# A change to a kernel

A Trainium2 kernel in raw Bass. Each change is traced through the code before it is run; then its result is given, and at the end why.

## The inputs

From the reference program:

~~~python
D_MODEL = 1024
BATCH = 1
SEQ = 256
DEPTH = 1
GRID_W = 64
CTX_LEN = 256
HEAD_DIM = 64
A_HEADS = 4
R_HEADS = 4
R_DK = 64
R_DV = 128
A_QK = A_HEADS * 2 * HEAD_DIM
A_V = A_HEADS * 2 * HEAD_DIM
R_QK = R_HEADS * R_DK
R_V = R_HEADS * R_DV
D_IN = 2 * A_QK + A_V + 2 * R_QK + 2 * R_V
D_MIX = A_V + R_V
Q_BLOCK = 128
RET_CHUNK = 128
ROPE_BASE = 10000.0
N_EXPERTS = 64
N_GROUPS = 8
TOPK_GROUPS = 4
TOP_K = 8
D_EXPERT = D_MODEL // 4
D_SHARED = D_MODEL // 4
ROUTED_SCALE = 2.5
MOE_BLOCK = 128
NORM_EPS = 1e-6
DEPTH_2 = 2
CHUNK = 64
N_EVEN = (DEPTH_2 + 1) // 2
N_ODD = DEPTH_2 // 2
DEEPNORM_ALPHA = (2.0 * DEPTH_2) ** 0.25
DEEPNORM_BETA = (8.0 * DEPTH_2) ** -0.25
D_FF = 2816
N_SUB = 3
LN_EPS = 1e-5
RMS_EPS = 1e-6
NEG_INF = -1e30
A_HEADS_2 = 8
A_HEAD_DIM = 64
A_WIDTH = A_HEADS_2 * A_HEAD_DIM
IDX_HEADS = 8
IDX_DIM = 64
TOPK_MAX = 256
SPARSE_Q_BLOCK = 32
B_HEADS = 4
B_HEAD_DIM = 128
B_WIDTH = B_HEADS * B_HEAD_DIM
CONV_K = 4
EVEN_IN = sum(EVEN_SIZES)
C_HEADS = 16
def setup_inputs(seed=0):
    out = dict(first_inputs(seed))
    for name, value in second_inputs(seed + 1).items():
        if name != "x":
            out[name + "_2"] = value
    return out
def setup_inputs(seed=0):
    import zlib
    import numpy as np
    out = dict(_drawn_inputs(seed))
    spreads = {}
    factors = {'lambda_k1': 8.0,
     'lambda_q2': 8.0,
     'mod_b_2': 3.779,
     'gdn_a_log_2': 8.0,
     'gdn_dt_bias_2': 2.959,
     'gdn_norm_g_2': 8.0,
     'mla_q_norm_g_2': 8.0,
     'mla_kv_norm_g_2': 8.0}
    for name, (base, spread) in spreads.items():
        noise = np.random.default_rng([zlib.crc32(name.encode()), seed]).standard_normal(out[name].shape)
        drawn = base * np.exp(spread * noise) if base else spread * noise
        out[name] = __import__('jax').numpy.asarray(drawn.astype(out[name].dtype))
    for name, factor in factors.items():
        out[name] = (out[name] * factor).astype(out[name].dtype)
    return out
~~~

## The kernel

This version passes the check below. Parts that the changes do not touch are left out, as marked.

~~~python
import math
from contextlib import ExitStack
import numpy as np
import concourse.bass as bass
from concourse import mybir
P = 128
D = 1024
KT = D // P
T = 256
TT = T // P
HALF = 256
N_EXP = 64
# ... lines 13 to 22 left out
C_QK = 96
# ... lines 24 to 36 left out
CAP = 64
N_BASE = N_EXP // 2
N_OVER = 16
N_PAIRS = N_BASE + N_OVER
N_BLOCKS = 2 * N_OVER
CELLS = 5
IN_FLIGHT = 2
PACED = CELLS
LOOKAHEAD = 4
NOWHERE = 1.0e6
FIRST_MODS = 12
DECAY_AT = (2, 4, 6)
# ... lines 49 to 55 stand in the diff
    base, over = list(range(2, N_BASE // 2)), list(range(N_BASE // 2, N_PAIRS // 2))
    while base or over:
        out += over[:1] + base[:2]
        over, base = over[1:], base[2:]
    return out
HYB_COLS = [0, 256, 512, 768, 1536, 1792, 1024, 1280, 2120, 2376, 2632, 2888, 3144, 3400, 3664, 3920]
PAIRS = pair_order()
CHUNKS = chunk_order()
PARAMS = {}
_at = 0
for _name, _n in [("norm1_g", 8), ("norm2_g", 8), ("final_g", 8), ("c", 8), ("c_ctx", 8), ("c2", 8),
# ... lines 67 to 72 left out
def shape_constants():
    p = np.arange(P)
    ident = np.eye(P, dtype=np.float32)
    ones = np.ones((P, P), np.float32)
    t = np.arange(T)
    inv = (np.float32(10000.0) ** (-np.arange(16, dtype=np.float32) / np.float32(16))).astype(np.float32)
    d = p % 64
    axis, half, f = d // 32, (d % 32) // 16, d % 16
    pos = np.where(axis[:, None] == 0, (t // 64)[None, :], (t % 64)[None, :]).astype(np.float32)
    ang = (pos * inv[f][:, None]).astype(np.float32).astype(np.float64)
    cos, sin = np.cos(ang).astype(np.float32), np.sin(ang).astype(np.float32)
    swap = np.zeros((P, P), np.float32)
# ... lines 85 to 89 left out
    always = np.concatenate([ident, ones, cos, sin, swap], axis=1)
    i = np.arange(T)[None, :]
    fwd, bwd = [], []
    for kt in range(2):
# ... lines 94 to 96 left out
    for kt in range(2):
# ... lines 98 to 102 left out
    dist = np.concatenate(fwd + bwd, axis=1).astype(np.float32)
    dirs = np.concatenate(mf + mb, axis=1).astype(np.float32)
# ... lines 105 to 110 left out
    chunk = np.concatenate(levels + [ii >= jj, ii > jj], axis=1).astype(np.float32)
    rot = np.zeros((P, C_QK + 1), np.float32)
    for q in range(16):
        rot[64 + 16 + q, 64 + q] = -1.0
        rot[64 + q, 64 + 16 + q] = 1.0
        rot[64 + q, C_QK] = inv[q]
        rot[80 + q, C_QK] = inv[q]
    heads = np.zeros((4, 4 * P), np.float32)
    for h in range(4):
        heads[h, h * P:(h + 1) * P] = 1.0
    tok = np.arange(T)
    before = np.concatenate([(kt * P + p)[:, None] < tok[None, :] for kt in range(2)], axis=1).astype(np.float32)
    wide = lambda row: np.broadcast_to(np.asarray(row, np.float32)[None, :], (P, len(row)))
    own = np.stack([8 * p, 8 * (P + p), p + 1, P + p + 1], axis=1).astype(np.float32)
    rows = np.zeros((P, P), np.float32)
    rows[0:N_EXP] = p[0:N_EXP, None] * P + p[None, :] + 1
    moe = np.concatenate([wide(np.arange(1, CAP + 1)), own, wide(CAP * np.arange(N_BLOCKS)), wide(np.arange(N_BLOCKS)),
                          rows], axis=1).astype(np.float32)
    return {"k_before": before, "k_moe": moe, "k_heads": heads, "k_always": always, "k_dist": dist, "k_dirs": dirs, "k_chunk": chunk, "k_rot": rot}
def build(nc, A, out, h2_rows, moe_rows):
    F32 = mybir.dt.float32
    I32 = mybir.dt.int32
    ALU = mybir.AluOpType
    ACT = mybir.ActivationFunctionType
    AX = mybir.AxisListType.X
    ctx = ExitStack()
    with ctx:
        sems = {}
        def S(name):
            if name not in sems:
                sems[name] = ctx.enter_context(nc.semaphore(name))
            return sems[name]
# ... lines 143 to 153 left out
        GW = sb("expert_weight", [P, 2, T])
        RR = sb("rinv", [P, 2 * T])
        MEAN = sb("mean", [P, T])
        K0 = sb("always", [P, 896])
# ... lines 158 to 167 left out
        IDX = sb("moe_index", [P, N_PAIRS, 2], I32)
        EIDX = sb("moe_expert_rows", [P, N_BLOCKS], I32)
        WS = sb("moe_slot_weight", [P, N_PAIRS])
        PS = ctx.enter_context(nc.psum_tensor("ps", [P, 8, 512], F32))
        IDN, ONES = K0[:, 0:128], K0[:, 128:256]
# ... lines 173 to 193 left out
        uses = {}
        def take(name, bank, full=None, free=None):
# ... lines 196 to 213 left out
        def plan(name, bank, full=None, free=None):
            return settle(take(name, bank, full, free))
# ... lines 216 to 222 left out
        for n in range(8):
            load(A["ada_early"][n], SLOT, ("ada_slot_done", n // 2 + 1))
# ... lines 225 to 233 left out
        for n in range(12):
# ... lines 235 to 240 left out
            load(A["w_in"][n], SLOT, rel)
# ... lines 242 to 264 left out
                load(w[n], SLOT, u.full)
        plan_out("wout", A["w_out"])
        plan("ms_second", 0)
        plan("router", 1, free=("router_sigmoid", 1))
        for n in range(4):
            plan(f"h2t{n}", 3 + n)
        plan("sh_gate", 2, free=("hidden_ready", 1))
        plan("sh_up", 0, free=("hidden_ready", 1))
        plan("rank", 1)
        for n in range(4):
            plan(f"sh_y{n}", 3 + n, full=("units_down", 1))
# ... lines 276 to 281 stand in the diff
            plan(f"mx{i}b", 1)
            plan(f"mg{i}", 2 + i % 2)
# ... lines 284 to 289 stand in the diff
        OVER_AT = [i for i in range(N_PAIRS) if PAIRS[i] >= N_BASE]
        NEED = []
        for i in range(N_PAIRS + 1):
            if i in BASE_AT:
                NEED += [(BASE_AT.index(i), "up_a"), (BASE_AT.index(i), "up_b")]
            if i - 1 in BASE_AT:
                NEED.append((BASE_AT.index(i - 1), "down"))
        CELL = {part: n for n, part in enumerate(NEED)}
        def cell(q, part):
            b = 7 + 2 * ((CELL[q, part] + 1) % CELLS)
            return BIG[:, b:b + 2, :]
        def cell_read(n):
            q, part = NEED[n]
            return uses[f"my{BASE_AT[q]}b" if part == "down" else f"mg{BASE_AT[q]}"].full
        def cell_in(n):
            return (f"cell_in{n % CELLS}", 16 * (n // CELLS + 1))
        def back_in(tt, k):
            return (f"back_in{4 * tt + k // 2}", 16)
        posts_needed = {lp: CHUNKS.index(lp // 2) + 1 for lp in range(N_PAIRS)}
        ph = {}
        unit0 = 1
        ffns = 0
        def plan_units(tag, n, gate, up, down):
            nonlocal unit0, ffns
            q = Use()
            q.n, q.unit0, q.L0, q.sum0, q.down0 = n, unit0, len(loads), ffns * (n - 1 + FAST_CHUNKS), ffns * DOWN_CHUNKS
            q.turn0, q.made0 = 4 * ffns, ffns * (n - 1)
            for e in range(n):
                used = ("hidden_ready", unit0 + e + 1)
                a = 4 * (e % 2)
                if e == 0:
                    plan(f"{tag}_gate0", 0, free=used)
# ... lines 322 to 343 left out
        def plan_ffn(tag, l, s):
            plan_units(tag, FFN_UNITS, A["ffn_gate"][2 * l + s], A["ffn_up"][2 * l + s], A["ffn_down"][2 * l + s])
# ... lines 346 to 372 left out
        for n, kind in enumerate(hyb_slots):
# ... lines 374 to 376 left out
            load(A["hyb_in"][n], SLOT, u.full)
        def plan_attn(tag, heads):
            for h in range(heads):
# ... lines 380 to 418 left out
        plan_out("hout", A["hyb_w_out"])
# ... lines 420 to 425 left out
        for n, w in enumerate([256, 256, 160]):
            u = plan(f"ml{n}", n, free=("latent_copied", n + 1))
            load(A[f"mla_in{n}"], KT * w, u.full)
# ... lines 429 to 435 left out
        for n in range(4):
            load(A["mla_q_up"][n], 3 * 384, uses[f"mq{2 * n + 1}"].full)
# ... lines 438 to 443 left out
        for n in range(2):
            load(A["mla_kv_up"][n], 2 * 1024, uses[f"mv{2 * n + 1}"].full)
        plan_attn("mla", 16)
        plan_out("mout", A["mla_w_out"])
# ... lines 448 to 450 left out
        def wait(eng, pair):
            eng.wait_ge(S(pair[0]), pair[1])
        def slot_view(L, width, kt=KT):
# ... lines 454 to 468 left out
        EB = ar(7168, 4, T)
        SD = AXS.rearrange("p (s k) t -> p s k t", s=2)
        ATTM = HID[:, :, :, :].rearrange("p a b t -> p (a b) t")
        RETM = U_IN[:, 4:8, :]
        MSQ = ar(13568, KT, T)
        SEL4 = ar(17664, 4, P)
        DIST = SQ[:, :, :].rearrange("p (a k) t -> p a k t", a=2)
        ADROW = [buf[0:2, a].rearrange("p b t -> p (b t)") for buf in (SIL, HID) for a in range(2)]
        ROWS = ar(0, 2, 8, D)
        H2T = SQ[:, :, :].rearrange("p (t a) n -> p t (a n)", t=2)
# ... lines 479 to 484 stand in the diff
        SH_UP = BIG[:, 2:4, :].rearrange("p a n -> p (a n)").rearrange("p (k g n) -> p k g n", k=KT, g=2)
        SH_DOWN = BIG[:, 4, :].rearrange("p (k n) -> p k n", k=2)
        C_ROW = AACC[:, :, :].rearrange("p a n -> p (a n)")
        C2_EARLY = SIL[:, :, :, :].rearrange("p a b t -> p (a b t)")
        P1 = MEAN[:, 0:4 * N_PAIRS].rearrange("p (l t b) -> p l t b", t=2, b=2)
        DW = K0[:, 256:256 + 12 * N_PAIRS].rearrange("p (l t b c) -> p l t b c", t=2, b=2, c=3)
        OH = [GW[:, :, :].rearrange("p a t -> p (a t)").rearrange("p (q s) -> p q s", s=CAP),
              BC[:, :].rearrange("p (q s) -> p q s", s=CAP)]
        BEFORE = GW
        C_SLOT, C_ROW0, C_TOK, C_J64, C_J = MC[:, 0:64], MC[:, 64:66], MC[:, 66:68], MC[:, 68:100], MC[:, 100:132]
# ... lines 495 to 497 left out
        TAB = PS[:, 7, 0:6 * N_PAIRS].rearrange("p (l c) -> p l c", c=6)
# ... lines 499 to 532 left out
        VV = ar(10752, 2, D)
# ... lines 534 to 588 left out
        y_of = lambda kt: PS[:, 4 + kt // 2, (kt % 2) * T:(kt % 2 + 1) * T]
        pi32 = float(np.float32(math.pi))
# ... lines 591 to 594 left out
        def _(sp):
            for s in range(2):
                sp.dma_start(XS[:, s].rearrange("p k t -> p (k t)"), A["streams"][s]).then_inc(S("streams_in"), 16)
            sp.dma_start(K0[:, :], A["k_always"][:, :]).then_inc(S("always_in"), 16)
            def fetch(L):
                view, n = loads[L]
                if L >= SLOTS:
                    wait(sp, released[L - SLOTS])
                sp.dma_start(WR[:, L % SLOTS, 0:n], view).then_inc(S(f"weights_in{L % SLOTS}"), 16)
# ... lines 604 to 608 left out
            def shared(name, dst, slots):
                for slot in slots:
                    wait(sp, released[18 + slot])
                sp.dma_start(dst, A[name]).then_inc(S(f"{name}_in"), 16)
            def base(q, part, *free):
                n = CELL[q, part]
                if n >= CELLS:
                    wait(sp, cell_read(n - CELLS))
                for f in free:
                    wait(sp, f)
                if n >= PACED:
                    wait(sp, cell_in(n - IN_FLIGHT))
                if part == "down":
                    src = A["exp_down"][2 * q * P:(2 * q + 2) * P, :].rearrange("(e p) n -> p e n", e=2)
                else:
                    expert = 2 * q + (part == "up_b")
                    src = A["exp_up"][expert * P:(expert + 1) * P, :].rearrange("p (a n) -> p a n", a=2)
                sp.dma_start(cell(q, part), src).then_inc(S(cell_in(n)[0]), 16)
            shared("shared_up", BIG[:, 2:4, :].rearrange("p a n -> p (a n)"), (0, 1))
            base(0, "up_a", uses["do3"].full, ("ret_weights", 4))
            base(0, "up_b", uses["ro3"].full)
            base(1, "up_a", ("mix_ready", 1))
            base(1, "up_b")
            shared("shared_down", BIG[:, 4, :], (2,))
            base(0, "down", released[23])
            for n in range(4):
                wait(sp, uses[f"h2t{n}"].free)
            for tt in range(TT):
                sp.dma_start(h2_rows[tt * P:(tt + 1) * P, :], H2T[:, tt, :]).then_inc(S("h2_stored"), 16)
# ... lines 638 to 655 stand in the diff
            fetch_all(ph["ffn1"].L0, FFN_LOADS)
            fetch_all(ph["ffn2"].L0, FFN_LOADS)
            fetch_all(L_MLA, 3)
            fetch_all(L_QUP, 4)
            fetch_all(L_KVUP, 2)
            fetch_all(out_loads["mout"], 4)
            fetch_all(ph["ffn3"].L0, FFN_LOADS)
            for n in range(4):
                sp.wait_ge(S("result_ready"), 2 * n + 2)
                sp.dma_start(out[:, 2 * n:2 * n + 2, :], X[:, 2 * n:2 * n + 2, :]).then_inc(S("out_stored"), 16)
            sp.wait_ge(S("out_stored"), 16 * 4)
        @block.tensor
        def _(pe):
# ... lines 669 to 671 left out
            def open_bank(name):
                u = uses[name]
                if u.prev is not None:
                    wait(pe, u.prev.free)
                return PS[:, u.bank]
            def full(ins, name):
                ins.then_inc(S(uses[name].full[0]), 1)
# ... lines 679 to 696 left out
            for q in range(16):
                if q % 4 == 0:
                    pe.wait_ge(S("ada_row_copied"), q // 4 + 1)
                last = nc.tensor.transpose(b[:, 2 * q:2 * q + 2], ADROW[q // 4][:, (q % 4) * P:(q % 4 + 1) * P],
                                           IDN[0:2, 0:2])
# ... lines 702 to 744 left out
            def diff_scores(u):
# ... lines 746 to 748 left out
                for m in range(2):
                    b = PS[:, uses[f"ds{u}a"].bank + m]
                    full(mm(b[:, :], DQ[64 * m:64 * m + 64, h, qt * P:(qt + 1) * P], DK[64 * m:64 * m + 64, h, :],
                            start=True, stop=True), f"ds{u}" + "ab"[m])
# ... lines 753 to 759 left out
            def diff_turn(u):
                pe.wait_ge(S("diff_weights"), u + 1)
                b = open_bank(f"dt{u}")
                for kb in range(4):
                    last = nc.tensor.transpose(b[:, kb * P:(kb + 1) * P], PR[:, u % 2, 0, kb * P:(kb + 1) * P], IDN)
                full(last, f"dt{u}")
            def ret_scores(h):
# ... lines 767 to 769 left out
                for m in range(2):
# ... lines 771 to 775 left out
                    full(last, f"rs{h}" + "ab"[m])
# ... lines 777 to 860 left out
            for kt in range(KT):
# ... lines 862 to 864 left out
                for tt in range(TT):
# ... lines 866 to 868 left out
            for n in range(4):
                b = open_bank(f"h2t{n}")
                tt, half = n // 2, n % 2
                for q in range(4):
                    last = nc.tensor.transpose(b[:, q * P:(q + 1) * P], U_IN[:, 4 * half + q, tt * P:(tt + 1) * P], IDN)
# ... lines 874 to 887 left out
            for kt in range(TT):
# ... lines 889 to 898 left out
            def table(k):
                pe.wait_ge(S("onehot"), k + 1)
                for a in range(2):
                    lp = 2 * CHUNKS[k] + a
                    for tt in range(TT):
                        last = mm(TAB[:, lp, :], OH[k % 2][:, 4 * a + 2 * tt:4 * a + 2 * tt + 2, :],
# ... lines 905 to 911 left out
            for q, src in enumerate((ROUTE_G, ROUTE_D)):
                for tt in range(TT):
                    last = nc.tensor.transpose(b[0:N_EXP, q * T + tt * P:q * T + (tt + 1) * P], src[:, tt, :], IDN)
            full(last, "ov_a")
            b = open_bank("ov_b")
            for tt in range(TT):
                nc.tensor.transpose(b[0:N_EXP, tt * P:(tt + 1) * P], ROUTE_W[:, tt, :], IDN)
            for q, src in enumerate((OV_BEG, OV_END)):
                last = nc.tensor.transpose(b[0:N_EXP, T + q * P:T + (q + 1) * P], src, IDN)
            full(last, "ov_b")
            pe.wait_ge(S("routed"), CHOSEN)
            for q in range(3):
                for tt in range(TT):
                    mm(OVP[:, q, tt, :], OV_T[:, q, tt * P:(tt + 1) * P], OV_SEL, start=True, stop=True)
            full(mm(OVE, C_EROW, OV_SEL, start=True, stop=True), "ov_p")
            def gather_in(i):
                bs = [open_bank(f"mx{i}{x}") for x in "ab"]
                pe.wait_ge(S(f"rows_in{i % LOOKAHEAD}"), 16 * (i // LOOKAHEAD + 1))
                for k in range(KT):
                    last = nc.tensor.transpose(bs[k // 4][:, (k % 4) * P:(k % 4 + 1) * P], XG[i % LOOKAHEAD][:, k * P:(k + 1) * P], IDN)
                    if k % 4 == 3:
                        full(last, f"mx{i}{'ab'[k // 4]}")
            def gate_up(i):
                b = open_bank(f"mg{i}")
                for x in "ab":
# ... lines 937 to 952 left out
            def hidden_turn(i):
# ... lines 954 to 956 left out
                for m in range(2):
                    last = nc.tensor.transpose(b[:, m * P:(m + 1) * P], h[:, m, :], IDN)
                full(last, f"mh{i}")
            def down(i):
                bs = [open_bank(f"my{i}{y}") for y in "ab"]
# ... lines 962 to 971 left out
                for y in range(2):
# ... lines 973 to 976 left out
                    full(last, f"my{i}{'ab'[y]}")
            gather_in(0)
            for i in range(N_PAIRS):
                gate_up(i)
                if i:
                    hidden_turn(i - 1)
                if i + 1 < N_PAIRS:
                    gather_in(i + 1)
                if i:
                    down(i - 1)
                for k in (2 + 2 * i, 3 + 2 * i):
                    if k < len(CHUNKS):
                        if k % 2 == 0:
# ... lines 990 to 1007 stand in the diff
            def fast(banks, w, sums, turned, src, k0, half, sums_at, first=True, last=True):
                x, y = (PS[:, b, :] for b in banks)
                at = lambda z, r: z[:, r * P:(r + 1) * P]
                block = lambda i, j: w[:, j * half:(j + 1) * half, i * P:(i + 1) * P]
                tok = lambda j, t: src[:, k0 + j * half:k0 + (j + 1) * half, t * P:(t + 1) * P]
                terms = [(at(x, 0), block(0, 0), tok(0, 0)), (at(y, 0), block(0, 1), tok(1, 0)),
                         (at(y, 2), block(1, 1), turned[:, 3]), (at(x, 1), sums[:, 0], turned[:, 0]),
                         (at(x, 3), sums[:, 1], turned[:, 1]), (at(x, 2), sums[:, 2], turned[:, 2]),
                         (at(y, 1), sums[:, 3], tok(1, 1))]
                for n, (dst, a, b) in enumerate(terms):
# ... lines 1018 to 1023 left out
            def units(tag, phase, norm):
# ... lines 1025 to 1048 left out
                def down(p, c):
# ... lines 1050 to 1065 left out
                    else:
                        for kt in range(DOWN_KT[c]):
                            for m in range(2):
                                ins = mm(y_of(6 + m), w[:, kt, m * P:(m + 1) * P], HIDA[:, k0 + kt, :],
# ... lines 1070 to 1101 left out
            def indexer():
# ... lines 1103 to 1108 left out
                for tt in range(TT):
# ... lines 1110 to 1115 left out
                for n in range(8):
                    r = slice(64 * (n % 2), 64 * (n % 2) + 64)
                    b = open_bank(f"ix{n}")
                    for qt in range(TT):
# ... lines 1120 to 1155 left out
            def scores_of(tag, score):
                def scores(h):
                    b = open_bank(f"{tag}_s{h}")
                    for qt in range(TT):
# ... lines 1160 to 1163 left out
            def attention(tag, heads, scores, value, probs, att, beside=None, begun=False):
                k0 = {"dsa": 0, "mla": 8}[tag]
                def product(h):
# ... lines 1167 to 1170 left out
                    for kb in range(TT):
                        last = mm(o[:, (h % 2) * T:(h % 2 + 1) * T], value(h // 2, kb), att[:, h % 2, kb, :],
                                  start=kb == 0, stop=kb == TT - 1)
# ... lines 1174 to 1180 left out
                for h in range(heads):
                    if h + 2 < heads:
# ... lines 1183 to 1185 left out
                    for kb in range(TT):
                        for qt in range(TT):
                            last = nc.tensor.transpose(b[:, kb * T + qt * P:kb * T + (qt + 1) * P],
                                                       probs[:, h % 2, qt, kb * P:(kb + 1) * P], IDN)
# ... lines 1190 to 1194 left out
                product(heads - 1)
# ... lines 1196 to 1214 left out
            for n in range(2, BZ_AT):
                if n == 6:
                    indexer()
                if n == BZ_AT - 1:
# ... lines 1219 to 1222 left out
                    for tt in range(TT):
                        mm(b[0:4, tt * P:(tt + 1) * P], s_g[:, 4 * tt:4 * tt + 4], incl_, start=True, stop=True)
                    for tt in range(TT):
                        last = nc.tensor.transpose(b[0:4, T + tt * P:T + (tt + 1) * P], s_beta[:, 4 * tt:4 * tt + 4], IDN)
# ... lines 1227 to 1233 left out
            for tt in range(TT):
                last = nc.tensor.transpose(b[:, 4 * tt:4 * tt + 4], GRW[:, tt * P:(tt + 1) * P], IDN[0:4, 0:4])
# ... lines 1236 to 1250 left out
            def values_turned(n):
                b = open_bank(f"gd_v{n}")
                for m in range(4):
                    h, tt = 2 * n + m // 2, m % 2
                    last = nc.tensor.transpose(b[:, m * P:(m + 1) * P], QKV[:, 8 + h, tt * P:(tt + 1) * P], IDN)
                full(last, f"gd_v{n}")
            def keys_turned():
                b = open_bank("gd_k0")
                for h in range(4):
                    last = nc.tensor.transpose(b[:, h * P:(h + 1) * P], QKV[:, 4 + h, 0:P], IDN)
                full(last, "gd_k0")
            for n in range(2):
                pe.wait_ge(S("inv_masked"), n + 1)
                b = open_bank(f"gx0_{n}")
                for m in range(4):
                    last = nc.tensor.transpose(b[:, m * P:(m + 1) * P], GOFF[:, 4 * n + m, :], IDN)
# ... lines 1267 to 1378 left out
            for n in range(2):
# ... lines 1380 to 1390 left out
                for tt in range(TT):
# ... lines 1392 to 1409 left out
        def _(act):
# ... lines 1411 to 1413 left out
            def full(name):
                wait(act, uses[name].full)
                return PS[:, uses[name].bank]
            def freed(ins, name):
                ins.then_inc(S(uses[name].free[0]), 1)
            act.dma_start(COLS[:, :], A["cols"]).then_inc(S("cols_in"), 16)
# ... lines 1420 to 1433 left out
            act.dma_start(SQ[:, :, :].rearrange("p a t -> p (a t)"), A["k_dist"][:, :]).then_inc(S("router_in"), 16)
            act.dma_start(RW[:, :, :].rearrange("p k n -> p (k n)"), A["router"]).then_inc(S("router_in"), 16)
            act.dma_start(BEFORE[:, :, :].rearrange("p a n -> p (a n)"), A["k_before"][:, :]).then_inc(S("router_in"), 16)
            act.dma_start(MC[:, :], A["k_moe"][:, :]).then_inc(S("router_in"), 16)
# ... lines 1438 to 1463 left out
            def diff_exp(u):
# ... lines 1465 to 1467 left out
                for m in range(2):
                    b = full(f"ds{u}" + "ab"[m])
# ... lines 1470 to 1538 left out
            def y_copy(i):
                b = full(f"my{i}a")
                if i == 2:
                    act.wait_ge(S("h2_stored"), 32)
                if i >= 4:
                    act.wait_ge(S(f"y_out{i % 4}"), 16 * (i // 4))
                freed(go(YB[i % 4][:, 0:512], b, ACT.Copy), f"my{i}a")
            xt_copy(0)
            for i in range(N_PAIRS):
                silu(i)
                if i + 1 < N_PAIRS:
# ... lines 1550 to 1552 left out
            y_copy(N_PAIRS - 1)
# ... lines 1554 to 1592 left out
            def exps_of(tag, logits, probs):
                def exps(h):
# ... lines 1595 to 1597 left out
                    for qt in range(TT):
# ... lines 1599 to 1636 left out
            def attention(tag, heads, exps, att, beside=None, begun=False):
# ... lines 1638 to 1646 left out
                for h in range(heads):
# ... lines 1648 to 1654 left out
                    if h + 2 < heads:
# ... lines 1656 to 1660 left out
                pair_out(heads // 2 - 1)
# ... lines 1662 to 1718 left out
            for n in range(2):
# ... lines 1720 to 1724 left out
                for tt in range(TT):
# ... lines 1726 to 1732 left out
        def _(pool):
            def spread(dst, src, name):
                pool.dma_start(dst, src.to_broadcast([P] + list(src.shape[1:]))).then_inc(S(name), 16)
            pool.dma_start(SM[:, 0:80], A["spread_small"]).then_inc(S("spread_in"), 16)
            pool.dma_start(BC[:, 0:256], A["spread_lambda"]).then_inc(S("spread_in"), 16)
            pool.dma_start(POSC[:, :], A["position_cols"]).then_inc(S("spread_in"), 16)
            spread(POSI[:, :], A["positions_2"][0:1, :], "spread_in")
            pool.wait_ge(S("ada_slot_done"), 3)
            spread(C_ROW, A["c_row"], "c_row_in")
            def mod_load(key, src):
                slot, k = mod_at[key]
                if k:
                    pool.wait_ge(S(f"mod_used{slot}"), k)
                pool.dma_start(MR[:, slot, :], src).then_inc(S(f"mod_in{slot}"), 16)
            for a in range(ADA_LATE):
                mod_load(("ada", a), A["ada_late"][a])
                if a == 1:
                    pool.wait_ge(S("h_ready"), 2)
                    pool.dma_start(DIRS[:, :, :, :].rearrange("p a b t -> p (a b t)"), A["k_dirs"][:, :]).then_inc(
                        S("dirs_in"), 16)
                    spread(C2_EARLY, A["c2_row"], "dirs_in")
            for m in range(FIRST_MODS):
                mod_load(("first", m), A["mod_w"][0, m])
            def gather(i):
                lp = PAIRS[i]
                pool.wait_ge(S("posted"), posts_needed[lp])
                if i < LOOKAHEAD:
                    pool.wait_ge(S("h2_stored"), 32)
                    wait(pool, uses["ov_b" if i < 2 else "sh_up"].full)
                else:
                    wait(pool, uses[f"mx{i - LOOKAHEAD}b"].full)
                nc.gpsimd.indirect_dma_start(XG[i % LOOKAHEAD], None, h2_rows[:, :],
                                             bass.IndirectOffsetOnAxis(ap=IDX[:, lp, 1:2], axis=0),
                                             bounds_check=T - 1, oob_is_err=False).then_inc(S(f"rows_in{i % LOOKAHEAD}"), 16)
            def overflow(k, kind):
                dst, w = (OVER_UP, A["exp_up"]) if kind == "up" else (OVER_DOWN, A["exp_down"])
# ... lines 1769 to 1773 left out
                        for slot in (3, 4):
                            wait(pool, released[18 + slot])
                else:
                    o = OVER_AT[k - 1]
                    wait(pool, uses[f"mg{o}" if kind == "up" else f"my{o}b"].full)
                for e in range(2):
                    nc.gpsimd.indirect_dma_start(dst[e], None, w,
                                                 bass.IndirectOffsetOnAxis(ap=EIDX[:, 2 * k + e:2 * k + e + 1], axis=0),
                                                 bounds_check=N_EXP * P - 1, oob_is_err=False).then_inc(
                        S(f"over_{kind}"), 16)
            def scatter(i):
                wait(pool, uses[f"my{i}a"].free)
                wait(pool, uses[f"my{i}b"].free)
                nc.gpsimd.indirect_dma_start(moe_rows[:, :], bass.IndirectOffsetOnAxis(ap=IDX[:, PAIRS[i], 0:1], axis=0),
                                             YB[i % 4], None, bounds_check=8 * T - 1, oob_is_err=False).then_inc(
                    S(f"y_out{i % 4}"), 16)
            def mod_loads(tag, a0=0, z=None):
                l, j0, n = MODS[tag]
                for a in range(a0, z or n):
                    mod_load((tag, a), A["mod_w"][l, j0 + a])
            for i in range(LOOKAHEAD):
                gather(i)
            up_turn = {0: 0}
            down_turn = {1: 0}
            for k in range(1, N_OVER):
                up_turn[OVER_AT[k - 1] + 1] = k
                down_turn[OVER_AT[k - 1] + 2] = k
            for i in range(N_PAIRS):
                if i + LOOKAHEAD < N_PAIRS:
                    gather(i + LOOKAHEAD)
                if i in up_turn:
# ... lines 1805 to 1813 stand in the diff
            mod_loads("hyb", 0, 2)
            pool.wait_ge(S("u_ready"), 5)
            nc.gpsimd.memset(CIN[:, :, 0:3], 0.0).then_inc(S("pads_zero"), 1)
            pool.dma_start(IKW[:, :, :].rearrange("p k n -> p (k n)"), A["hyb_ikw"]).then_inc(S("tables_in"), 16)
            pool.dma_start(KCH, A["k_chunk"].rearrange("p (a n) -> p a n", a=9)).then_inc(S("tables_in"), 16)
            pool.dma_start(HSEL[0:4], A["k_heads"].rearrange("p (a n) -> p a n", a=4)).then_inc(S("tables_in"), 16)
            mod_loads("hyb", 2)
            pool.wait_ge(S("u_ready"), 12)
            for tag in ("ffn1", "ffn1_end", "ffn2", "ffn2_end"):
                mod_loads(tag)
            pool.wait_ge(S("u_ready"), 17)
            pool.dma_start(KROT, A["k_rot"][:, :]).then_inc(S("rot_in"), 16)
            mod_loads("mla")
        @block.vector
        def _(dve):
# ... lines 1829 to 1837 left out
            def full(name):
                wait(dve, uses[name].full)
                return PS[:, uses[name].bank]
            def freed(ins, name):
                tell(ins, *uses[name].free)
# ... lines 1843 to 1846 left out
            def ts_(out_, a, s1, op0, s2=None, op1=None):
                if op1 is None:
                    return V.tensor_scalar(out_, a, s1, None, op0)
                return V.tensor_scalar(out_, a, s1, s2, op0, op1)
            def stt(out_, a, s1, b, op0, op1):
                return V.scalar_tensor_tensor(out=out_, in0=a, scalar=s1, in1=b, op0=op0, op1=op1)
# ... lines 1853 to 1866 left out
            def log1p_exp(k):
# ... lines 1868 to 1873 left out
                for c in (15, 13, 11, 9, 7, 5, 3):
                    link(stt(t(5), t(5), 1.0 / c, t(4), AD, M))
                link(stt(t(6), t(5), 1.0, t(3), AD, M))
# ... lines 1877 to 1885 left out
            freed(ts_(RR[:, :], b, 1.0 / D, M, NORM_EPS, AD), "ms_first")
# ... lines 1887 to 1895 left out
            link(stt(MODE[:, 8:16, :], MODE[:, 8:16, :], 1.0, g, AD, M))
# ... lines 1897 to 1903 left out
            tell(stt(s_logg, t(6), -2.0, t(0), M, AD), "logg", 1)
# ... lines 1905 to 1959 left out
            def diff_weigh(u):
# ... lines 1961 to 1965 left out
                tell(stt(PR[:, u % 2, 0, :], PR[:, u % 2, 0, :], s_r[:, k:k + 1], PR[:, u % 2, 1, :], M, AD),
# ... lines 1967 to 1975 left out
            def ret_weigh(h):
# ... lines 1977 to 1980 left out
                tell(stt(flat, PS[:, b0:b0 + 2, :].rearrange("p a n -> p (a n)"), 0.125, flat, M, M), "ret_weights", h + 1)
# ... lines 1982 to 1990 left out
            link(V.tensor_copy(SEL4[0:4], IDN[0:4, 0:4].unsqueeze(2).to_broadcast([4, 4, P])))
# ... lines 1992 to 2021 left out
            for n in range(2):
                b = full(f"ha{n}")
                ins = stt(MIX[:, 2 * n:2 * n + 2, :].rearrange("p a t -> p (a t)"), ATTM[:, 2 * n:2 * n + 2].rearrange("p a t -> p (a t)"),
# ... lines 2025 to 2029 left out
            link(stt(RG, RETM, col("ret_g"), RG, M, M))
# ... lines 2031 to 2042 left out
            def add_products(tag, gate, base, dst):
                for kt in range(KT):
                    if kt % 2 == 0:
                        full(f"{tag}{kt // 2}")
                    ins = stt(dst[:, kt, :], y_of(kt), gate[:, kt:kt + 1], base[:, kt, :], M, AD)
                    if kt % 2:
                        freed(ins, f"{tag}{kt // 2}")
            link(stt(sc2, MODA[:, 16:24], 1.0, col("norm2_g", 0, 8), AD, M))
            add_products("wout", MODA[:, 0:8], X, X)
            def rms(name, eps):
                b = full(name)
                freed(ts_(RR[:, 0:T], b[:, 0:T], 1.0 / D, M, eps, AD), name)
# ... lines 2055 to 2069 left out
            for tt in range(TT):
                V.tensor_copy(DW[:, :, tt, :, 1], C_TOK[:, tt:tt + 1].unsqueeze(1).to_broadcast([P, N_PAIRS, 2]))
            for tt in range(TT):
# ... lines 2073 to 2077 left out
            for tt in range(TT):
# ... lines 2079 to 2084 left out
            for tt in range(TT):
# ... lines 2086 to 2094 left out
            for tt in range(TT):
# ... lines 2096 to 2098 left out
            for tt in range(TT):
# ... lines 2100 to 2102 left out
            for tt in range(TT):
# ... lines 2104 to 2111 left out
            for tt in range(TT):
                ins = stt(P1[:, 0:N_BASE, tt, :], by_pair(pos)[:, :, tt], 1.0, by_pair(ROUTE_X)[:, :, tt], AD, M)
            link(ins)
            def onehot(k):
                if k >= 2:
                    dve.wait_ge(S("table_full"), k - 1)
                lp = 2 * CHUNKS[k]
                want = P1[:, lp:lp + 2].rearrange("p l t b -> p (l t b)").unsqueeze(2).to_broadcast([P, 8, CAP])
                tt_(OH[k % 2], want, over(C_SLOT, 8), ALU.is_equal).then_inc(S("onehot"), 1)
            def post(k):
                dve.wait_ge(S("table_full"), 2 * (k // 2) + 2)
                lps = slice(2 * CHUNKS[k], 2 * CHUNKS[k] + 2)
                away = s_tmp[:, 4 * (k % 2):4 * (k % 2) + 4].rearrange("p (l c) -> p l c", c=2)
                for b in range(2):
                    r = slice(64 * b, 64 * b + 64)
                    got = TAB[r, lps, 3 * b:3 * b + 3]
                    V.tensor_copy(WS[r, lps], got[:, :, 2])
                    ins = ts_(away[r], got[:, :, 0:2], 0.5, ALU.is_lt, NOWHERE, M)
# ... lines 2130 to 2136 stand in the diff
            count = b[:, 128:192]
            link(ts_(OV_N, count, 64.0, ALU.is_gt))
            for c in (128.0, 192.0):
                ins = stt(OV_N, count, c, OV_N, ALU.is_gt, AD)
                if c == 128.0:
                    link(ins)
            freed(ins, "rank")
            link(V.tensor_tensor_scan(OV_END, ONES[:, 0:N_EXP], OV_N, 0.0, M, AD))
            link(tt_(OV_BEG, OV_END, OV_N, SU))
            link(ts_(OV_OFF, OV_BEG, 64.0, M, -64.0, AD))
            link(tt_(ROUTE_G, ROUTE_X, over(OV_OFF, 2), M))
            for tt in range(TT):
# ... lines 2149 to 2155 left out
            tell(stt(OV_SEL, C_J[0:N_EXP], OV_LO, OV_TMP, ALU.is_ge, M), "routed", CHOSEN)
            for kt in range(KT):
                b = full(f"sh_y{kt // 2}")
                ins = stt(X[:, kt, :], b[:, (kt % 2) * T:(kt % 2 + 1) * T], MODA[:, 24 + kt:25 + kt], X[:, kt, :], M, AD)
# ... lines 2160 to 2162 left out
            for tt in range(TT):
# ... lines 2164 to 2168 left out
            link(stt(EIDX[:, :], OVE, -0.75, s_tmp[:, 8:40], AD, AD))
# ... lines 2170 to 2176 left out
            def gated(i):
                dve.wait_ge(S("silu_done"), i + 1)
                b = PS[:, uses[f"mg{i}"].bank]
                done(stt(HID[:, i % 2, 0, :], SIL[:, i % 2, 0, :], WS[:, PAIRS[i]:PAIRS[i] + 1], b[:, HALF:2 * HALF], M, M),
# ... lines 2181 to 2184 left out
            def y_copy(i):
                b = full(f"my{i}b")
                if i == 2:
                    dve.wait_ge(S("h2_stored"), 32)
                if i >= 4:
                    dve.wait_ge(S(f"y_out{i % 4}"), 16 * (i // 4))
                done(V.tensor_copy(YB[i % 4][:, 512:1024], b), f"my{i}b")
            xt_copy(0)
            for i in range(N_PAIRS):
                for k in (2 * i, 2 * i + 1):
                    if i and k < len(CHUNKS):
                        post(k)
                for k in (2 * i + 2, 2 * i + 3):
                    if k < len(CHUNKS):
                        onehot(k)
                if i:
                    ht_copy(i - 1)
                gated(i)
                if i + 1 < N_PAIRS:
                    xt_copy(i + 1)
# ... lines 2205 to 2210 stand in the diff
                block = lambda i, j: w[..., j * half:(j + 1) * half, i * P:(i + 1) * P]
                link(tt_(dst(0), block(1, 0), block(1, 1), AD))
                link(tt_(dst(1), dst(0), block(0, 0), SU))
                tt_(dst(2), block(0, 0), block(1, 0), SU)
                return tt_(dst(3), block(0, 1), dst(1), SU)
            def slot_in(L):
                dve.wait_ge(S(f"weights_in{L % SLOTS}"), 16 * (L // SLOTS + 1))
            def up_weight_sums(tag, e):
                q = ph[tag]
                L = q.L0 + 2 * e
# ... lines 2221 to 2312 left out
            for k in range(0, 8, 2):
                wait(dve, back_in(0, k))
                if k == 0:
                    link(tt_(ROWS[:, 0, 0, :], ROWS[:, 0, 0, :], ROWS[:, 0, 1, :], AD))
                else:
                    link(tt_(ROWS[:, 0, k, :], ROWS[:, 0, k, :], ROWS[:, 0, k + 1, :], AD))
                    link(tt_(ROWS[:, 0, 0, :], ROWS[:, 0, 0, :], ROWS[:, 0, k, :], AD))
# ... lines 2320 to 2355 left out
            def layer_norm(k, tag, ytag):
# ... lines 2357 to 2361 left out
                def product(kt):
                    y = HID[:, 0, kt % 2, :] if ffn and kt < 6 else y_of(kt)
                    return stt(AXS[:, kt, :], y, g1c[:, kt:kt + 1], AXS[:, kt, :], M, AD)
# ... lines 2365 to 2400 left out
                freed(ts_(MEAN[:, :], b[:, 0:T], -1.0 / D, M), f"{tag}_sum")
                link(tt_(RR[:, T:2 * T], MEAN[:, :], MEAN[:, :], M))
                b = full(f"{tag}_sq")
                freed(stt(RR[:, 0:T], b[:, 0:T], 1.0 / D, RR[:, T:2 * T], M, SU), f"{tag}_sq")
# ... lines 2405 to 2427 left out
            def visible(dst):
                for qt in range(TT):
# ... lines 2430 to 2434 left out
            link(ts_(IWAB[:, :, 0:8], IWAB[:, :, 0:8], float(np.float32(IDX_HEADS ** -0.5)), M))
            for n in range(8):
                dve.wait_ge(S("relu_done"), n + 1)
                for qt in range(TT):
# ... lines 2439 to 2441 left out
                    else:
                        ins = stt(SCORE[:, qt, :], r, IWAB[:, qt, n:n + 1], SCORE[:, qt, :], M, AD)
# ... lines 2444 to 2449 left out
            for qt in range(TT):
# ... lines 2451 to 2455 left out
                link(stt(NM[:, qt, :], WORK, -2e38, VIS[:, qt, :], ALU.is_le, M))
            link(ts_(NM, NM, -NEG, M, NEG, AD))
            for qt in range(TT):
# ... lines 2459 to 2468 left out
            link(stt(s_g, t(6), 2.0, s_kd, M, AD))
# ... lines 2470 to 2472 left out
            tell(stt(gv, gv, -1.0, over(s_nega, 2), M, M), "gates", 1)
# ... lines 2474 to 2484 left out
            def alibi(lg, b, h):
                return stt(lg, flat(DISTP), -float(np.float32(2.0 ** (-(h + 1)))), b, M, AD)
            dsa_soft = soft_of("dsa", LOG, alibi)
            for c in range(12):
# ... lines 2489 to 2496 left out
                for k in range(1, 4):
                    ins = stt(QKV[:, c, :], CIN[:, c, k:k + T], col("conv", 12 * k + c), QKV[:, c, :], M, AD)
# ... lines 2499 to 2502 left out
            def delta_beside(h):
# ... lines 2504 to 2530 left out
                if h in (5, 6):
                    for n in range(2 * h - 10, 2 * h - 8):
                        b = full(f"l2s{n}")
                        x = flat(QKV[:, 2 * n:2 * n + 2, :])
                        freed(stt(x, x, float(np.float32(P ** -0.5)), b, M, M) if n < 2 else tt_(x, x, b, M), f"l2s{n}")
            def attention(tag, heads, soft, probs, beside=None, begun=False):
# ... lines 2537 to 2540 left out
                for h in range(heads):
# ... lines 2542 to 2546 left out
                    if h + 2 < heads:
# ... lines 2548 to 2564 left out
            eye = over(IDN, 4)
# ... lines 2566 to 2619 left out
            link(stt(BZ, OT, col("gdn_g"), BZ, M, M))
# ... lines 2621 to 2640 left out
            c3 = float(np.float32(2 * math.pi - c1 - c2))
            link(ts_(NN, ANG, float(np.float32(1 / (2 * math.pi))), M, magic, AD))
            link(ts_(NN, NN, -magic, AD))
            for c in (c1, c2, c3):
                link(stt(ANG, NN, -c, ANG, M, AD))
# ... lines 2646 to 2648 left out
            tell(ts_(MCOS[R96], NN, -1.0, M, float(np.float32(math.pi / 2)), AD), "angles", 1)
# ... lines 2650 to 2656 left out
            for kt in range(3):
                link(stt(CQ[:, kt, :], CQ[:, kt, :], col("q_g", kt), MTMP[:, 0:T], M, M))
            for kt in range(2):
                ins = stt(CKV[:, kt, :], CKV[:, kt, :], col("kv_g", kt), MTMP[:, T:2 * T], M, M)
# ... lines 2661 to 2676 left out
            attention("mla", 16, soft_of("mla", MLOG, lambda lg, b, h: stt(lg, b, float(np.float32(C_QK ** -0.5)), flat(MNM), M, AD)),
# ... lines 2678 to 2694 left out
def layouts(inputs):
# ... lines 2696 to 2707 left out
    out["position_cols"] = g["positions_2"][0].reshape(TT, P).T
    out["c_row"] = g["c"].reshape(1, D)
    out["c2_row"] = g["c_2"].reshape(1, D)
    ada = g["ada_w"][0]
    out["ada_early"] = tiles(ada[:, 0:2 * D], HALF)
    out["ada_late"] = dot_tiles(ada[:, 2 * D:])
# ... lines 2714 to 2723 left out
    out["shared_down"] = by_rows(g["shared_w2"][0], np.arange(D))
# ... lines 2725 to 2741 left out
def kernel(**inputs):
# ... lines 2743 to 2750 left out
    out = nc.dram_tensor("out", (P, KT, T), mybir.dt.float32, kind="ExternalOutput").ap()
    h2_rows = nc.dram_tensor("h2_rows", (T, D), mybir.dt.float32, kind="Internal").ap()
    moe_rows = nc.dram_tensor("moe_rows", (8 * T, D), mybir.dt.float32, kind="Internal").ap()
    build(nc, aps, out, h2_rows, moe_rows)
    r = run_bass_kernel_spmd(nc, [arrays], core_ids=[0])
    return r.results[0]["out"].transpose(2, 1, 0).reshape(1, T, D)
~~~

## The check

Each version is built for the chip and then run in the instruction-level simulator with its race detector on. The run must end, and the outputs must be finite and agree with the reference within bounds. A version can fail by a data race, a semaphore race, a deadlock, NaN or inf, wrong values, a read of memory that it has not written, or a refusal by the build. The simulator fills memory that was never written with NaN and refuses most reads of bytes that still belong to an earlier tile.

## Change 1, to the kernel above

~~~diff
--- before.py
+++ after.py
@@ -49,7 +49,7 @@
 SILU_AT = {10: (0,), 11: (1,), 12: (2, 3), 13: (4, 5)}
 def pair_order():
     base, over = iter(range(N_BASE)), iter(range(N_BASE, N_PAIRS))
-    kinds = "bbbb" + "obb" * 12 + "ob" * 4
+    kinds = "bbbbb" + "obb" * 11 + "ob" * 4 + "bo"
     return [next(base) if k == "b" else next(over) for k in kinds]
 def chunk_order():
     out = [0, 1]
@@ -276,6 +276,7 @@
         plan("ov_a", 0)
         plan("ov_b", 1)
         plan("ov_p", 7, free=("posted", 3))
+        N_SENT = N_PAIRS - 2
         plan("moe_tab", 7, full=("table_full", len(CHUNKS)), free=("posted", len(CHUNKS)))
         for i in range(N_PAIRS):
             plan(f"mx{i}a", 0)
@@ -284,6 +285,7 @@
             plan(f"mh{i}", 4)
             plan(f"my{i}a", 5)
             plan(f"my{i}b", 6)
+        plan("moe_sel", 0)
         for n in range(4):
             plan(f"moe_r{n}", 4 + n, free=("x_ready", 2) if n == 3 else None)
         BASE_AT = [i for i in range(N_PAIRS) if PAIRS[i] < N_BASE]
@@ -479,6 +481,7 @@
         halves = lambda x: [x[:, 4 * b:4 * b + 4, :].rearrange("p a n -> p (a n)") for b in range(2)]
         XG = halves(AXS) + halves(U_IN)
         XGT = [MIX[:, 4 * b:4 * b + 4, :].rearrange("p a (c n) -> p a c n", c=2) for b in range(2)]
+        SLOT_OF = XG[(N_PAIRS - 3) % LOOKAHEAD][:, 0:2 * T]
         YB = [MR[:, 0, 0:D], MR[:, 0, D:2 * D]] + halves(SQ)
         OVER_UP = [BIG[:, 1 + 2 * e:3 + 2 * e, :].rearrange("p a n -> p (a n)") for e in range(2)]
         OVER_DOWN = [BIG[:, 5 + e, :] for e in range(2)]
@@ -638,18 +641,19 @@
             for q, part in NEED[CELLS:]:
                 base(q, part)
             first_units = ph["ffn0"].L0
+            for b in range(4):
+                sp.wait_ge(S(f"y_out{b}"), 16 * len(range(b, N_SENT, 4)))
+            wait(sp, uses[f"my{N_SENT}b"].full)
+            back = moe_rows.rearrange("(t p k) n -> t p k n", t=2, p=P)
+            for k in range(0, 8, 2):
+                for tt in (1, 0):
+                    sp.dma_start(ROWS[:, tt, k:k + 2, :], back[tt, :, k:k + 2, :]).then_inc(S(back_in(tt, k)[0]), 16)
             for slot in range(SLOTS):
                 o = OVER_AT[-1]
                 last = uses[f"mg{o}"].full if slot < 3 else uses[f"my{o}b"].full if slot < 5 else cell_read(
                     max(n for n in range(len(NEED)) if n % CELLS == 4))
                 wait(sp, last)
                 fetch(first_units + slot)
-            for b in range(4):
-                sp.wait_ge(S(f"y_out{b}"), 16 * N_PAIRS // 4)
-            back = moe_rows.rearrange("(t p k) n -> t p k n", t=2, p=P)
-            for k in range(0, 8, 2):
-                for tt in (1, 0):
-                    sp.dma_start(ROWS[:, tt, k:k + 2, :], back[tt, :, k:k + 2, :]).then_inc(S(back_in(tt, k)[0]), 16)
             fetch_all(first_units + SLOTS, FFN_LOADS - SLOTS)
             fetch_all(L_HYB, 16)
             fetch_all(out_loads["hout"], 4)
@@ -990,18 +994,32 @@
                             pe.wait_ge(S("posted"), k)
                         table(k)
             hidden_turn(N_PAIRS - 1)
+            b = open_bank("moe_sel")
+            for j in range(2):
+                hot = OH[j]
+                for tt in range(TT):
+                    last = nc.tensor.transpose(b[:, (2 * j + tt) * P:(2 * j + tt + 1) * P],
+                                               hot[:, 4 + 2 * tt:6 + 2 * tt, :].rearrange("p a s -> p (a s)"), IDN)
+            full(last, "moe_sel")
             down(N_PAIRS - 1)
             for n in range(4):
                 open_bank(f"moe_r{n}")
+            wait(pe, uses["moe_sel"].free)
+            for x in "ab":
+                wait(pe, uses[f"my{N_PAIRS - 1}{x}"].free)
+            for kt in range(KT):
+                for j in range(2):
+                    mm(y_of(kt), YB[(N_SENT + j) % 4][:, kt * P:(kt + 1) * P], SLOT_OF[:, j * T:(j + 1) * T],
+                       start=kt % 2 == 0 and j == 0, stop=False)
             for k in range(0, 8, 2):
                 wait(pe, back_in(1, k))
                 for k in (k, k + 1):
                     for kt in range(KT):
                         mm(y_of(kt)[:, P:2 * P], ROWS[:, 1, k, kt * P:(kt + 1) * P], IDN,
-                           start=k == 0 and kt % 2 == 0, stop=k == 7 and kt % 2 == 1)
+                           start=False, stop=False)
             pe.wait_ge(S("routed"), ADDED)
             for kt in range(KT):
-                last = nc.tensor.transpose(y_of(kt)[:, 0:P], ROWS[:, 0, 0, kt * P:(kt + 1) * P], IDN)
+                last = mm(y_of(kt)[:, 0:P], ROWS[:, 0, 0, kt * P:(kt + 1) * P], IDN, start=False, stop=kt % 2 == 1)
                 if kt % 2:
                     full(last, f"moe_r{kt // 2}")
             squares_sum("ms_third", 6)
@@ -1805,9 +1823,8 @@
                     overflow(up_turn[i], "up")
                 if i in down_turn:
                     overflow(down_turn[i], "down")
-                if i:
+                if 0 < i <= N_SENT:
                     scatter(i - 1)
-            scatter(N_PAIRS - 1)
             pool.wait_ge(S("x_ready"), 2)
             mod_loads("ffn0")
             mod_loads("ffn0_end")
@@ -2130,7 +2147,11 @@
                 link(ins)
                 for b in range(2):
                     r = slice(64 * b, 64 * b + 64)
-                    ins = stt(IDX[r, lps, :], TAB[r, lps, 3 * b:3 * b + 2], -0.75, away[r], AD, AD)
+                    if k < len(CHUNKS) - 2:
+                        ins = stt(IDX[r, lps, :], TAB[r, lps, 3 * b:3 * b + 2], -0.75, away[r], AD, AD)
+                    else:
+                        stt(IDX[r, lps, 0:1], TAB[r, lps, 3 * b:3 * b + 1], -0.75, away[r, :, 0:1], AD, AD)
+                        ins = ts_(IDX[r, lps, 1:2], TAB[r, lps, 3 * b + 1:3 * b + 2], -0.75, AD, 0.0, ALU.max)
                 tell(ins, "posted", k + 1)
             onehot(0)
             onehot(1)
@@ -2205,6 +2226,8 @@
                 if i:
                     y_copy(i - 1)
             ht_copy(N_PAIRS - 1)
+            b = full("moe_sel")
+            freed(V.tensor_copy(SLOT_OF, b), "moe_sel")
             y_copy(N_PAIRS - 1)
             def weight_sums(w, dst):
                 half = w.shape[-2] // 2
~~~

### Trace

1. The hunks in order.
- `kinds` gets a new pair order.
- `N_SENT = N_PAIRS - 2` = 46.
- `plan("moe_sel", 0)` adds a use of PSUM bank 0.
- `SLOT_OF` is 512 columns of `XG[(48-3) % 4]` = `XG[1]`, the second half of AXS.
- On sync, the `back_in` loads into ROWS move ahead of the first `fetch`. Their waits become `y_out{b}` at `16 * len(range(b, N_SENT, 4))` plus `my46b` full.
- On the tensor queue come four transposes of OH into `moe_sel`, then 16 matmuls YB × SLOT_OF into banks 4–7. The ROWS products lose their start flag, and the final transposes become matmuls.
- On gpsimd, `scatter(46)` and `scatter(47)` vanish.
- On vector, IDX for the last two chunks is computed in two parts, with column 1 clamped at 0, and a copy from bank 0 to `SLOT_OF` is added.

2. Pair order. "bbbbb" gives 5 b, "obb"*11 gives 22 b and 11 o, "ob"*4 gives 4 and 4, and "bo" gives 1 and 1. That makes 32 b and 16 o, 48 in all. The overs stand at 5, 8, …, 35, 38, 40, 42, 44 and 47. Pair 46 is the last base, lp 31. Pair 47 is the last over, lp 47. `up_turn[45]` = 15 and `down_turn[46]` = 15, both inside the loop.

3. Does an earlier base starve on its posting? CHUNKS is 0, 1, 16, 2, 3, 17, …, 22, 14, 15, 23, which is 24 chunks. Position 4 is base 4, chunk 2, k = 3, so it needs `posted` 4. Vector posts k = 2, 3 at trip 1, from tables 2 and 3 that the tensor queue makes in trip 0. The tensor queue needs `mx4` only in trip 3. A middle over at position 20 is lp 37, chunk 18, k = 8, long posted. No cycle appears.

4. Cells. NEED starts 0a, 0b, 1a, 1b, down 0, which matches the five hand-written `base` calls. It ends with up_a 31, up_b 31, down 30 (n = 94), down 31 (n = 95), 96 parts in all. Slot 5 waits on `cell_read(94)`, the read in `my45b`. By the released-slot pairs, slots 0 to 5 seem to be BIG rows 2 to 7, and n = 94 is the last part in row 7. That agrees.

5. May ROWS be loaded before pair 47 is computed? The line defining `ar` is left out. If ROWS lies over the base cells, the last reader of those cells is down 31, in `my46b`. `wait(sp, uses[f"my{N_SENT}b"].full)` covers it, and pair 47 uses OVER_UP and OVER_DOWN in rows 1 to 6. The move is guarded on that reading.

6. Scatter counts. `if 0 < i <= N_SENT: scatter(i - 1)` runs for i = 1..46, so pairs 0..45 are scattered. Buffers 0 and 1 get 12 each, buffers 2 and 3 get 11 each. The sync waits are 192, 192, 176, 176, which are exact. `y_copy(46)` and `y_copy(47)` wait for 16*11 = 176 on buffers 2 and 3, which is reached. No hang.

7. The selection matrix. k = 22 is chunk 15 (lp 30, 31) in OH[0], and k = 23 is chunk 23 (lp 46, 47) in OH[1]. `hot[:, 4 + 2 * tt:6 + 2 * tt, :]` is a = 1, so lp 31 and lp 47, with 2*64 = 128 slots. Transposed, it is slots by tokens at column (2j+tt)*128. The four blocks fill 512 fp32, one bank. `SLOT_OF[:, j*T:(j+1)*T]` matches, and YB[(46+j) % 4] is YB[2] and YB[3], the buffers that pairs 46 and 47 fill. The operands are in SBUF with 128 partitions and are legal.

8. PSUM flags. For each bank the even kt, j = 0 matmul has start true over columns 0..255 and clears the bank's bits. The j = 1 matmul adds. The odd kt, j = 0 matmul has start false, finds clear bits and overwrites. This is the first idiom the Trainium skill's PSUM page gives for two groups in one bank. The ROWS products then add, and the former transposes become matmuls that also add. The sums are shaped rightly.

9. Order around `SLOT_OF`. XG[1] was last gathered for pair 45 and read by the transposes of `gather_in(45)`. The vector copy waits on `moe_sel` full, which is later on the tensor queue, where matmuls complete in program order. The tensor queue reads SLOT_OF after `moe_sel` free and after both `my47` frees. Whether later vector work (SD is also a view of AXS) overwrites it too early lies in left-out lines, and no finding rests there.

10. IDX. `ts_(…, -0.75, AD, 0.0, ALU.max)` passes s1 = -0.75, op0 add, s2 = 0.0, op1 max. An empty slot becomes 0 and token t becomes t + 0.25, as before. Column 0 still carries NOWHERE for empty slots. The slices are [64, 2, 1] throughout. Empty slots then hold token 0's row with the weight from the table's third column, 0, so they give finite zeros.

11. What does moe_rows hold for assignments handled by lp 31 and 47? It is `nc.dram_tensor("moe_rows", (8 * T, D), …, kind="Internal")`, 2048 rows, 8 for each of 256 tokens. The only printed writer is the indirect scatter. `own` gives 8*p and 8*(P+p) as row bases, so each token's eight selected experts own its eight rows. Before the change all 48 pairs were scattered and every assignment's row got data. Now the rows belonging to lp 31 (two base experts, up to 64 tokens each) and to lp 47 are written by nobody.

12. Are those rows still read? `for k in range(0, 8, 2): for tt in (1, 0): … back[tt, :, k:k + 2, :]` loads all 2048 rows without a mask. For tt = 1, every `ROWS[:, 1, k, …]` is multiplied by IDN. For tt = 0, vector adds all eight with `tt_(ROWS…, AD)`. Nothing leaves out the rows of the unsent pairs.

13. Could lp 31 be empty? There are 256*8 = 2048 assignments over 64 experts, an average of 32 each. A pair of base experts with no token at all is very unlikely. Does anything zero moe_rows or those ROWS entries? No printed line does, and the diff adds none. The old design had no need of it: at most 2048/64 = 32 overflow blocks are required, and N_BLOCKS = 32 covers them. The clamp in step 10 protects YB only, not the DRAM rows.

14. Follow one token t ≥ 128 that chose an expert of lp 31. Its product comes rightly through YB × SLOT_OF. Its DRAM row is untouched and so holds the simulator's NaN. The sync DMA reads it for ROWS, and if that read were let through, the identity matmul would spread NaN over every token column of that half, since NaN times 0 is NaN. The first event is the DMA's read of unwritten DRAM.

15. Weighing. Order, counts, cells, PSUM flags and the selection matrix hold on the printed lines. An early overwrite of AXS is only possible. The read-back of moe_rows rows whose scatter was removed occurs on every schedule unless a left-out line fills that tensor. The forecast is a read of never-written memory, with NaN as its second face.

Verdict before the run: it reads memory that it has not written, or goes out of bounds (chance of passing: 13 in 100).

### Result

The version produced NaN or inf.

~~~text
NonfiniteError: moe_rows has 37888 nan elements, 14.453125%
~~~

## Trying a fix

Steps 11, 12 and 14 found it. The read-back takes 128 × 2 rows of 1024 elements, and 37888 NaN elements are 37 whole rows, 14.453125% of it: rows of `moe_rows` that the dropped scatters of pairs 46 and 47 left unwritten. They need zeros.

~~~diff
--- before.py
+++ after.py
@@ -643,5 +643,5 @@
             first_units = ph["ffn0"].L0
             for b in range(4):
-                sp.wait_ge(S(f"y_out{b}"), 16 * len(range(b, N_SENT, 4)))
+                sp.wait_ge(S(f"y_out{b}"), 16 * (len(range(b, N_SENT, 4)) + (b < 2)))
             wait(sp, uses[f"my{N_SENT}b"].full)
             back = moe_rows.rearrange("(t p k) n -> t p k n", t=2, p=P)
@@ -1826,4 +1826,13 @@
                 if 0 < i <= N_SENT:
                     scatter(i - 1)
+            empty = XG[(N_PAIRS - 4) % LOOKAHEAD]
+            wait(pool, uses[f"mx{N_PAIRS - 4}b"].full)
+            nc.gpsimd.memset(empty, 0.0).then_inc(S("onehot"), 1)
+            pool.wait_ge(S("onehot"), len(CHUNKS) + 1)
+            for j in range(2):
+                nc.gpsimd.indirect_dma_start(moe_rows[:, :],
+                                             bass.IndirectOffsetOnAxis(ap=IDX[:, PAIRS[N_SENT + j], 0:1], axis=0),
+                                             empty, None, bounds_check=8 * T - 1, oob_is_err=False).then_inc(
+                    S(f"y_out{j}"), 16)
             pool.wait_ge(S("x_ready"), 2)
             mod_loads("ffn0")
~~~

The rows of lp 31 and lp 47 become zero before sync loads them, so only YB × SLOT_OF supplies their products. `y_out0` and `y_out1` end at 208, and their added increments follow the last buffer waits at 176. `onehot` reaches 25 only after the tensor queue passed 24, ahead of `mx44b`, so no new semaphore is needed. Left-out code likely reuses `XG[0]` only after the read-back; that and a hidden second fault are the risks. Chance of passing: 80 in 100.

The patched version passed the check.

The run confirms that zero rows for lp 31 and lp 47 end the NaN and that the outputs agree with the reference; the patched version was not run on a chip. This cures the fault. The 128 × 2 rows counted above are those of one of the eight `back_in` loads; the whole read-back takes 2048 rows, so the 37 rows are only that load's share of the unwritten rows. The patch gives up a part of the change: gpsimd again issues two scatters, now of zeros, and the `back_in` loads wait for them. That `XG[0]` is reused only after the read-back was a guess at left-out lines, marked likely.

## Why change 1 failed

The deciding rule comes from the code and the simulator's NaN fill: a row of an internal DRAM tensor that is read and summed must have been written. Before the change all 48 pairs were scattered, so each assignment's row had its data.

A chip could be harmed too. No printed line of the failing version fills the rows, and both the identity matmuls and the vector adds take whatever the DRAM holds (not run).

The trace in hindsight. The forecast was right in cause. Steps 11, 12 and 14 decided it and hold. Its wording put the never-written read first and NaN second; the check reports that same read as NaN in `moe_rows`. The result bears on step 13: lp 31 and lp 47 were not both empty, but it does not show how the missing rows divide between the two. Steps 4 and 5 rested partly on the left-out lines of `released` and `ar`, and step 9 left later writes to AXS open. The patched version keeps those orders and passes in the simulator, which settles nothing about the chip.

To carry over. When a change removes some scatters into a DRAM buffer because their data takes another path, check whether the full read-back still sums the rows they used to write, and what fills those rows instead.
